# FFN matmuls split into two 64-row halves of the contraction, with paired PSUM accumulators

A Trainium2 kernel in Tile, reviewed for correctness before it was run.

## The reference

~~~python
import jax, jax.numpy as jnp
from jax import lax
import numpy as np
D_MODEL = 1024
BATCH = 1
SEQ = 512
DEPTH = 2
N_HEADS = 16
N_KV_HEADS = 4
HEAD_DIM = 64
GROUP = N_HEADS // N_KV_HEADS
Q_BLOCK = 128
ROPE_THETA = 10000.0
ROPE_HALF = HEAD_DIM // 2
GRID_W = 64
D_RNN = 1024
N_RNN_BLOCKS = 16
RNN_BLOCK = D_RNN // N_RNN_BLOCKS
CONV_W = 4
CONV_PAD = (2, 1)
LRU_C = 8.0
D_FF = 2816
FFN_RESID = 0.5
N_BRANCH = 2
EPS = 1e-6
Q_COLS = N_HEADS * HEAD_DIM
KV_COLS = N_KV_HEADS * HEAD_DIM
IN_COLS = Q_COLS + 2 * KV_COLS + 2 * D_RNN + N_BRANCH * D_MODEL
SPLITS = (Q_COLS, Q_COLS + KV_COLS, Q_COLS + 2 * KV_COLS,
          Q_COLS + 2 * KV_COLS + D_RNN, Q_COLS + 2 * KV_COLS + 2 * D_RNN)
kernel_name = "griffin_gated_gqa_rglru_macaron_encoder"
def rmsnorm(x, g):
    xf = x.astype(jnp.float32)
    y = xf * lax.rsqrt(jnp.mean(xf * xf, axis=-1, keepdims=True) + EPS)
    return (y * g.astype(jnp.float32)).astype(x.dtype)
def swiglu(x, w1, w2):
    gu = x @ w1
    g, u = jnp.split(gu, 2, axis=-1)
    return (jax.nn.silu(g) * u) @ w2
def rope_tables(seq):
    rows = seq // GRID_W
    row = jnp.repeat(jnp.arange(rows, dtype=jnp.int32), GRID_W).astype(jnp.float32)
    col = jnp.tile(jnp.arange(GRID_W, dtype=jnp.int32), rows).astype(jnp.float32)
    inv = ROPE_THETA ** (-jnp.arange(0, ROPE_HALF, 2, dtype=jnp.float32) / ROPE_HALF)
    ang_r = row[:, None] * inv[None, :]
    ang_c = col[:, None] * inv[None, :]
    return (jnp.cos(ang_r)[:, None], jnp.sin(ang_r)[:, None],
            jnp.cos(ang_c)[:, None], jnp.sin(ang_c)[:, None])
def apply_rope(x, tabs):
    cr, sr, cc, sc = tabs
    xf = x.astype(jnp.float32)
    r1, r2, c1, c2 = jnp.split(xf, 4, axis=-1)
    out = jnp.concatenate([r1 * cr - r2 * sr, r2 * cr + r1 * sr,
                           c1 * cc - c2 * sc, c2 * cc + c1 * sc], axis=-1)
    return out.astype(x.dtype)
def block_attention(q, k, v):
    b, s = q.shape[0], q.shape[1]
    nb = s // Q_BLOCK
    scale = HEAD_DIM ** -0.5
    qb = (q * scale).reshape(b, nb, Q_BLOCK, N_KV_HEADS, GROUP, HEAD_DIM).transpose(1, 0, 2, 3, 4, 5)
    def one_block(qi):
        sc = jnp.einsum('bqhgd,bkhd->bhgqk', qi, k).astype(jnp.float32)
        p = jax.nn.softmax(sc, axis=-1)
        return jnp.einsum('bhgqk,bkhd->bqhgd', p.astype(v.dtype), v)
    o = lax.map(one_block, qb)
    return o.transpose(1, 0, 2, 3, 4, 5).reshape(b, s, Q_COLS)
def depthwise_conv(x, w, bias):
    y = lax.conv_general_dilated(x, w[:, None, :], window_strides=(1,), padding=[CONV_PAD],
                                 dimension_numbers=('NWC', 'WIO', 'NWC'),
                                 feature_group_count=D_RNN)
    return y + bias
def _lin_combine(c1, c2):
    a1, b1 = c1
    a2, b2 = c2
    return a1 * a2, a2 * b1 + b2
def rg_lru(x, wa, ba, wx, bx, lam, reverse):
    b, s, _ = x.shape
    xb = x.reshape(b, s, N_RNN_BLOCKS, RNN_BLOCK)
    r = jax.nn.sigmoid((jnp.einsum('bsnc,ncd->bsnd', xb, wa).reshape(b, s, D_RNN) + ba).astype(jnp.float32))
    i = jax.nn.sigmoid((jnp.einsum('bsnc,ncd->bsnd', xb, wx).reshape(b, s, D_RNN) + bx).astype(jnp.float32))
    log_a = -LRU_C * r * jax.nn.softplus(-lam.astype(jnp.float32))
    a = jnp.exp(log_a)
    u = jnp.sqrt(-jnp.expm1(2.0 * log_a)) * (i * x.astype(jnp.float32))
    _, h = lax.associative_scan(_lin_combine, (a, u), axis=1, reverse=reverse)
    return h
def setup_inputs(seed: int = 0) -> dict:
    key = jax.random.key(seed)
    ks = jax.random.split(key, 24)
    f32 = jnp.float32
    def nrm(k, shape, scale):
        return jax.random.normal(k, shape, f32) * scale
    def gain(k, shape):
        return 1.0 + 0.02 * jax.random.normal(k, shape, f32)
    L = DEPTH
    u = jax.random.uniform(ks[16], (L, 2, D_RNN), f32, 0.9, 0.999)
    p = u ** (1.0 / LRU_C)
    lam = jnp.log(p) - jnp.log1p(-p)
    return {
        "x": jax.random.normal(ks[0], (BATCH, SEQ, D_MODEL), f32),
        "ffn1_norm": gain(ks[1], (L, D_MODEL)),
        "ffn1_w1": nrm(ks[2], (L, D_MODEL, 2 * D_FF), D_MODEL ** -0.5),
        "ffn1_w2": nrm(ks[3], (L, D_FF, D_MODEL), D_FF ** -0.5),
        "mix_norm": gain(ks[4], (L, D_MODEL)),
        "w_in": nrm(ks[5], (L, D_MODEL, IN_COLS), D_MODEL ** -0.5),
        "b_gate": nrm(ks[6], (L, N_BRANCH, D_MODEL), 0.01),
        "q_norm": gain(ks[7], (L, HEAD_DIM)),
        "k_norm": gain(ks[8], (L, HEAD_DIM)),
        "w_attn_o": nrm(ks[9], (L, Q_COLS, D_MODEL), Q_COLS ** -0.5),
        "conv_w": nrm(ks[10], (L, CONV_W, D_RNN), CONV_W ** -0.5),
        "conv_b": nrm(ks[11], (L, D_RNN), 0.01),
        "lru_wa": nrm(ks[12], (L, 2, N_RNN_BLOCKS, RNN_BLOCK, RNN_BLOCK), RNN_BLOCK ** -0.5),
        "lru_ba": nrm(ks[13], (L, 2, D_RNN), 0.01),
        "lru_wx": nrm(ks[14], (L, 2, N_RNN_BLOCKS, RNN_BLOCK, RNN_BLOCK), RNN_BLOCK ** -0.5),
        "lru_bx": nrm(ks[15], (L, 2, D_RNN), 0.01),
        "lru_lambda": lam,
        "w_rnn_o": nrm(ks[17], (L, D_RNN, D_MODEL), D_RNN ** -0.5),
        "w_out": nrm(ks[18], (L, D_MODEL, D_MODEL), D_MODEL ** -0.5),
        "ffn2_norm": gain(ks[19], (L, D_MODEL)),
        "ffn2_w1": nrm(ks[20], (L, D_MODEL, 2 * D_FF), D_MODEL ** -0.5),
        "ffn2_w2": nrm(ks[21], (L, D_FF, D_MODEL), D_FF ** -0.5),
    }
def reference(x, ffn1_norm, ffn1_w1, ffn1_w2, mix_norm, w_in, b_gate, q_norm, k_norm,
              w_attn_o, conv_w, conv_b, lru_wa, lru_ba, lru_wx, lru_bx, lru_lambda,
              w_rnn_o, w_out, ffn2_norm, ffn2_w1, ffn2_w2):
    b, s, _ = x.shape
    tabs = rope_tables(s)
    for l in range(DEPTH):
        x = x + FFN_RESID * swiglu(rmsnorm(x, ffn1_norm[l]), ffn1_w1[l], ffn1_w2[l])
        h = rmsnorm(x, mix_norm[l])
        proj = h @ w_in[l]
        q, k, v, xr, yr, gl = jnp.split(proj, SPLITS, axis=-1)
        q = apply_rope(rmsnorm(q.reshape(b, s, N_HEADS, HEAD_DIM), q_norm[l]), tabs)
        k = apply_rope(rmsnorm(k.reshape(b, s, N_KV_HEADS, HEAD_DIM), k_norm[l]), tabs)
        v = v.reshape(b, s, N_KV_HEADS, HEAD_DIM)
        attn = block_attention(q, k, v) @ w_attn_o[l]
        xc = depthwise_conv(xr, conv_w[l], conv_b[l])
        hr = (rg_lru(xc, lru_wa[l, 0], lru_ba[l, 0], lru_wx[l, 0], lru_bx[l, 0], lru_lambda[l, 0], False)
              + rg_lru(xc, lru_wa[l, 1], lru_ba[l, 1], lru_wx[l, 1], lru_bx[l, 1], lru_lambda[l, 1], True))
        rnn = (hr.astype(x.dtype) * jax.nn.gelu(yr)) @ w_rnn_o[l]
        gates = jax.nn.sigmoid(gl.reshape(b, s, N_BRANCH, D_MODEL) + b_gate[l])
        merged = gates[:, :, 0] * attn + gates[:, :, 1] * rnn
        x = x + merged @ w_out[l]
        x = x + FFN_RESID * swiglu(rmsnorm(x, ffn2_norm[l]), ffn2_w1[l], ffn2_w2[l])
    return x
_drawn_inputs = setup_inputs
def setup_inputs(seed=0):
    import zlib
    import numpy as np
    out = dict(_drawn_inputs(seed))
    spreads = {}
    factors = {'ffn1_norm': 4.251,
     'mix_norm': 3.919,
     'b_gate': 8.0,
     'q_norm': 8.0,
     'k_norm': 8.0,
     'lru_ba': 8.0,
     'lru_bx': 8.0,
     'ffn2_norm': 5.348}
    for name, (base, spread) in spreads.items():
        noise = np.random.default_rng([zlib.crc32(name.encode()), seed]).standard_normal(out[name].shape)
        drawn = base * np.exp(spread * noise) if base else spread * noise
        out[name] = __import__('jax').numpy.asarray(drawn.astype(out[name].dtype))
    for name, factor in factors.items():
        out[name] = (out[name] * factor).astype(out[name].dtype)
    return out
~~~

## The kernel before

This version passed the check below.

~~~python
import heapq
from contextlib import ExitStack
import concourse.bass as bass
import concourse.tile as tile
from concourse import mybir
from concourse._compat import with_exitstack
F32 = mybir.dt.float32
F32R = mybir.dt.float32r
F16 = mybir.dt.float16
ACTF = mybir.ActivationFunctionType
ALU = mybir.AluOpType
AX = mybir.AxisListType.X
L = 2
S = 512
D = 1024
KD = D // 128
FF = 2816
KF = FF // 128
NH = 16
NKV = 4
HD = 64
EPS = 1e-6
P_G1, P_GM, P_G2, P_CW, P_CB, P_BA, P_BX, P_LAM, P_BG, P_QN, P_KN = (
    0, 8, 16, 24, 56, 64, 80, 96, 112, 128, 192)
NPRM = 256
GELU_K = 0.7978845608028654
KC = 4
NT = 99
LOAD_AHEAD = 9
SPLIT_AHEAD = 6
PV_LAG = 6
N_LAGS = (4, 2)
G_LAGS = (1, 2, 3, 5, 7)
U_LAGS = (1, 5, 7, 9, 11, 14)
R_LAGS = (1, 2, 5, 1, 2, 6, 9, 13, 15)
GATES_1 = (1, 1, 1, 1, 1, 0, 0, 0)
GATES_2 = (1, 1, 1, 1, 1, 1, 0, 0)
GATES_3 = 1
GATES_4 = 0
AO_AT = 4
Q1_AT = 0
RATES = {"kv": 0.0, "q": 0.33, "xr": 0.33, "gA": 0.33, "gB": 0.33, "yr": 0.33, "lru0": 0.3, "lru1": 0.3, "rnn": 0.6, "aoa": 0.6, "ao": 0.0, "wo": 0.0}
@with_exitstack
def tile_griffin_encoder(
    ctx: ExitStack,
    tc: tile.TileContext,
    xT: bass.AP,
    w1a: bass.AP,
    w2a: bass.AP,
    w1b: bass.AP,
    w2b: bass.AP,
    wqkv: bass.AP,
    wfm: bass.AP,
    wao: bass.AP,
    wro: bass.AP,
    wout: bass.AP,
    lruw: bass.AP,
    prm: bass.AP,
    rope: bass.AP,
    ident: bass.AP,
    outT: bass.AP,
):
    nc = tc.nc
    V, A, G, SP, PE = nc.vector, nc.scalar, nc.gpsimd, nc.sync, nc.tensor
    const = ctx.enter_context(tc.tile_pool(name="const", bufs=1))
    pool = ctx.enter_context(tc.tile_pool(name="pool", bufs=NT))
    smp = ctx.enter_context(tc.tile_pool(name="smp", bufs=8))
    lay = ctx.enter_context(tc.tile_pool(name="lay", bufs=2))
    psp = ctx.enter_context(tc.tile_pool(name="psp", bufs=8, space=bass.MemoryType.PSUM))
    drm = ctx.enter_context(tc.tile_pool(name="drm", bufs=1, space=bass.MemoryType.DRAM))
    count = [0]
    def nm(p):
        count[0] += 1
        return f"{p}{count[0]}"
    def T(p, dtype=F32, shape=(128, 512)):
        return pool.tile(list(shape), dtype, name=nm(p), tag="T")
    def PS():
        return psp.tile([128, 512], F32, name=nm("ps"), tag="ps")
    def sm(p, n=1):
        return smp.tile([128, n], F32, name=nm(p), tag=f"sm{n}")
    def act(out, in_, func, **kw):
        A.activation(out, in_, func, **kw)
    def tt(out, a, b, op):
        V.tensor_tensor(out=out, in0=a, in1=b, op=op)
    def stt(out, a, s, b, op0, op1):
        V.scalar_tensor_tensor(out=out, in0=a, scalar=s, in1=b, op0=op0, op1=op1)
    def gtt(out, a, b, op):
        G.tensor_tensor(out=out, in0=a, in1=b, op=op)
    def gts(out, a, s1, s2, op0=ALU.mult, op1=ALU.mult):
        G.tensor_scalar(out=out, in0=a, scalar1=s1, scalar2=s2, op0=op0, op1=op1)
    def f32(ap):
        return ap.bitcast(F32)
    pend = []
    clock = [0, 0]
    launcher = []
    def later(n, fn):
        clock[1] += 1
        heapq.heappush(pend, (clock[0] + n, clock[1], fn))
    def step():
        clock[0] += 1
        while pend and pend[0][0] <= clock[0]:
            heapq.heappop(pend)[2]()
        for f in launcher:
            f()
    def drain():
        while pend:
            step()
    chunks = []
    KS = {"aoa": (0, KD // 2), "ao": (KD // 2, KD)}
    def add_chunks(w, ka, kb):
        for k0 in range(ka, kb, KC):
            kn = min(KC, kb - k0)
            chunks.append((w[:, k0:k0 + kn, :], kn * 128))
    def ffn_chunks(w1, w2):
        for j in range(KF):
            add_chunks(w1[j], 0, KD)
            add_chunks(w1[KF + j], 0, KD)
        for m in range(KD):
            add_chunks(w2[m], 0, KF)
    mix_ops = [("kv", 0), ("q", 0)]
    gates = [(g, m) for m in range(KD) for g in ("gB", "gA")]
    for c in range(KD):
        mix_ops.append(("xr", c))
        mix_ops += [gates.pop(0) for _ in range(GATES_1[c])]
        if c:
            mix_ops.append(("lru0", c - 1))
        mix_ops += [gates.pop(0) for _ in range(GATES_2[c])]
        if c:
            mix_ops.append(("lru1", c - 1))
        mix_ops.append(("yr", c))
        if c == Q1_AT:
            mix_ops.append(("q", 1))
    mix_ops += [gates.pop(0) for _ in range(GATES_3)]
    mix_ops.append(("lru0", KD - 1))
    mix_ops += [gates.pop(0) for _ in range(GATES_4)]
    mix_ops.append(("lru1", KD - 1))
    mix_ops += gates
    for m in range(KD):
        mix_ops.append(("rnn", m))
        if m >= AO_AT:
            mix_ops.append(("aoa", m - AO_AT))
    mix_ops += [("aoa", m) for m in range(KD - AO_AT, KD)]
    for op in ("ao", "wo"):
        for m in range(KD):
            mix_ops.append((op, m))
    for l in range(L):
        ffn_chunks(w1a[l], w2a[l])
        for op, m in mix_ops:
            if op[:3] == "lru":
                d = int(op[3])
                chunks.append((lruw[l, m, :, 2 * d:2 * d + 2, :], 256))
            elif op in ("kv", "q"):
                for k in range(KD):
                    chunks.append((wqkv[l, 0 if op == "kv" else 1 + m, k], 512))
            else:
                w = {"xr": (wfm, 0), "yr": (wfm, 8), "gA": (wfm, 16), "gB": (wfm, 24),
                     "rnn": (wro, 0), "aoa": (wao, 0), "ao": (wao, 0), "wo": (wout, 0)}[op]
                add_chunks(w[0][l, w[1] + m], *KS.get(op, (0, KD)))
        ffn_chunks(w1b[l], w2b[l])
    loaded = {}
    split = {}
    pos = [0, 0, 0]
    def load_to(n):
        while pos[0] < min(n, len(chunks)):
            ap, cols = chunks[pos[0]]
            t = T("wr")
            dst = t[:, 0:cols]
            if len(ap.shape) == 3:
                dst = dst.rearrange("p (a b) -> p a b", a=ap.shape[1])
            SP.dma_start(out=dst, in_=ap)
            loaded[pos[0]] = t
            pos[0] += 1
    def split_to(n):
        while pos[1] < min(n, len(chunks)):
            ap, cols = chunks[pos[1]]
            wr = loaded.pop(pos[1])[:, 0:cols]
            wht, wlt = T("wh", F32R), T("wl", F32R)
            wh, wl = wht[:, 0:cols], wlt[:, 0:cols]
            act(wh, wr, ACTF.Copy)
            tt(wl, wr, f32(wh), ALU.subtract)
            split[pos[1]] = (wh, wl)
            pos[1] += 1
    def next_w():
        i = pos[2]
        pos[2] += 1
        load_to(i + 1)
        split_to(i + 1)
        load_to(i + 1 + LOAD_AHEAD)
        split_to(i + 1 + SPLIT_AHEAD)
        return split.pop(i)
    def mm3(ps, wh, wl, xh, xl, start, stop):
        PE.matmul(ps, wh, xh, start=start, stop=False)
        PE.matmul(ps, wh, xl, start=False, stop=False)
        PE.matmul(ps, wl, xh, start=False, stop=stop)
    def run(ps, rhs, ka=0, kb=KD):
        for k in range(ka, kb):
            if k % KC == 0:
                wh, wl = next_w()
            sl = slice(k % KC * 128, (k % KC + 1) * 128)
            xh, xl = rhs[k]
            mm3(ps, wh[:, sl], wl[:, sl], xh, xl, k == ka, k == kb - 1)
            if k % 2 == 1:
                step()
    ones = const.tile([128, 128], F32R, name="ones")
    idn = const.tile([128, 128], F32, name="idn")
    tabs = const.tile([128, 2, 4, HD], F32, name="tabs")
    epsb = const.tile([128, 1], F32, name="epsb")
    gsave = drm.tile([2 * KD, 128, S], F32, name="gsave")
    xsave = drm.tile([KD, 128, S], F32, name="xsave")
    x = [None] * KD
    prm_t = {}
    def load_prm(l):
        t = lay.tile([128, NPRM], F32, name=nm("prm"), tag="prm")
        SP.dma_start(out=t, in_=prm[l])
        prm_t[l] = t
    class Norm:
        def __init__(self, l, col):
            self.l, self.col = l, col
            self.h = [None] * KD
            self.acc = None
            self.n = 0
        def add(self, k):
            self.add_h(k)
            self.add_sq(k)
            if k == KD - 1:
                self.close()
        def add_h(self, k):
            g = prm_t[self.l][:, self.col + k:self.col + k + 1]
            hh = T("hh", F32R)
            hl = T("hl", F32R)
            act(hh, x[k], ACTF.Copy, scale=g)
            stt(hl, x[k], g, f32(hh), ALU.mult, ALU.subtract)
            self.h[k] = (hh, hl)
        def add_sq(self, k):
            sq = T("sq")
            act(sq, x[k], ACTF.Square)
            if self.n == 0:
                self.acc = sq
            else:
                gtt(self.acc, self.acc, sq, ALU.add)
            self.n += 1
        def close(self):
            self.ah = T("ah", F32R)
            self.al = T("al", F32R)
            act(self.ah, self.acc, ACTF.Copy)
            tt(self.al, self.acc, f32(self.ah), ALU.subtract)
        def finish(self, tok=False):
            ps = PS()
            PE.matmul(ps, ones, self.ah, start=True, stop=False)
            PE.matmul(ps, ones, self.al, start=False, stop=True)
            std = T("std")
            act(std, ps, ACTF.Sqrt, scale=1.0 / D, bias=epsb)
            r = T("R")
            V.reciprocal(r, std)
            rtok = None
            if tok:
                d3 = T("rd").rearrange("p (t j) -> p t j", t=4)
                tt(d3, r.rearrange("p (t j) -> p t j", t=4), idn.unsqueeze(1).to_broadcast([128, 4, 128]), ALU.mult)
                rtok = sm("rtok", 4)
                V.tensor_reduce(out=rtok, in_=d3, op=ALU.add, axis=AX)
            return r, rtok
    def ffn(norm, on_x, during=None, r_at=0):
        h = norm.h
        at = [None] * KF
        R = [None]
        wait = []
        def evac(fn):
            if R[0] is None:
                wait.append(fn)
            else:
                later(1, fn)
        def evac_g(j, ps, st):
            g = T("g")
            th = T("th")
            w = T("w")
            tt(g, ps, R[0], ALU.mult)
            act(th, g, ACTF.Tanh, scale=0.5)
            st["w"] = w
            later(1, lambda: stt(w, th, 1.0, g, ALU.add, ALU.mult))
        def evac_u(j, ps, st):
            if "w" not in st:
                later(1, lambda: evac_u(j, ps, st))
                return
            u = T("u")
            tt(u, ps, R[0], ALU.mult)
            tt(u, u, st["w"], ALU.mult)
            ah = T("ah", F32R)
            al = T("al", F32R)
            act(ah, u, ACTF.Copy)
            tt(al, u, f32(ah), ALU.subtract)
            at[j] = (ah, al)
        for j in range(KF):
            st = {}
            ps = PS()
            run(ps, h)
            if j == r_at:
                R[0] = norm.finish()[0]
                for i, fn in enumerate(wait):
                    later(1 + 2 * i, fn)
            evac(lambda j=j, ps=ps, st=st: evac_g(j, ps, st))
            ps = PS()
            run(ps, h)
            if j < KF - 1:
                evac(lambda j=j, ps=ps, st=st: evac_u(j, ps, st))
            else:
                evac_u(j, ps, st)
        for m in range(KD):
            ps = PS()
            if m == 1 and during:
                during()
            run(ps, at, 0, KF)
            def fin(m=m, ps=ps):
                stt(x[m], ps, 0.25, x[m], ALU.mult, ALU.add)
                on_x(m)
            if m < KD - 1:
                later(1, fin)
            else:
                fin()
    def layer_vectors(l):
        p = prm_t[l]
        v = {}
        hb = lay.tile([128, 48], F32, name=nm("hb"), tag="hb")
        V.tensor_scalar(out=hb[:, 0:32], in0=p[:, P_BA:P_BA + 32], scalar1=0.5, scalar2=None, op0=ALU.mult)
        V.tensor_scalar(out=hb[:, 32:48], in0=p[:, P_BG:P_BG + 16], scalar1=0.5, scalar2=None, op0=ALU.mult)
        v["hb"] = hb
        lam = p[:, P_LAM:P_LAM + 16]
        w = lay.tile([128, 6, 16], F32, name=nm("sp"), tag="sp")
        y, q, ww, acc, hc, nhc = (w[:, i] for i in range(6))
        act(y, lam, ACTF.Abs)
        act(y, y, ACTF.Exp, scale=-1.0)
        V.tensor_scalar(out=q, in0=y, scalar1=2.0, scalar2=None, op0=ALU.add)
        V.reciprocal(q, q)
        tt(q, y, q, ALU.mult)
        tt(ww, q, q, ALU.mult)
        V.memset(acc, 1.0 / 19)
        for n in range(17, 0, -2):
            tt(acc, acc, ww, ALU.mult)
            V.tensor_scalar(out=acc, in0=acc, scalar1=1.0 / n, scalar2=None, op0=ALU.add)
        tt(acc, acc, q, ALU.mult)
        V.tensor_scalar(out=hc, in0=lam, scalar1=-1.0, scalar2=0.0, op0=ALU.mult, op1=ALU.max)
        stt(hc, acc, 2.0, hc, ALU.mult, ALU.add)
        V.tensor_scalar(out=nhc, in0=hc, scalar1=2.0, scalar2=None, op0=ALU.mult)
        V.tensor_scalar(out=hc, in0=hc, scalar1=-4.0, scalar2=None, op0=ALU.mult)
        v["hc"], v["nhc"] = hc, nhc
        scs = lay.tile([128, 8], F32, name=nm("scs"), tag="scs")
        gsc = T("gsc")
        tb = {}
        for i, (name, col) in enumerate((("q", P_QN), ("k", P_KN))):
            g = p[:, col:col + HD]
            ga = gsc[:, i * 256:i * 256 + HD]
            gl = gsc[:, i * 256 + 64:i * 256 + 128]
            act(ga, g, ACTF.Abs)
            mx = scs[:, i:i + 1]
            V.tensor_reduce(out=mx, in_=ga, op=ALU.max, axis=AX)
            V.tensor_scalar(out=mx, in0=mx, scalar1=1e-30, scalar2=None, op0=ALU.max)
            iv = scs[:, 2 + i:3 + i]
            V.reciprocal(iv, mx)
            V.tensor_scalar(out=gl, in0=g, scalar1=iv, scalar2=1024.0, op0=ALU.mult, op1=ALU.mult)
            cs = T("cs", F32, (128, 2, 4, HD))
            tt(cs[:, 0], tabs[:, 0], gl.unsqueeze(1).to_broadcast([128, 4, HD]), ALU.mult)
            for b in range(2):
                for s_ in range(2):
                    d0 = b * 32 + s_ * 16
                    s0 = b * 32 + (1 - s_) * 16
                    tt(cs[:, 1, :, d0:d0 + 16], tabs[:, 1, :, d0:d0 + 16],
                       gl[:, s0:s0 + 16].unsqueeze(1).to_broadcast([128, 4, 16]), ALU.mult)
            tb[name] = cs
        sc = scs[:, 4:5]
        tt(sc, scs[:, 0:1], scs[:, 1:2], ALU.mult)
        V.tensor_scalar(out=sc, in0=sc, scalar1=0.125 * 2.0 ** -20, scalar2=None, op0=ALU.mult)
        v["sc"] = sc
        v["tb"] = tb
        return v
    def mix(l, norm, v, on_x):
        p = prm_t[l]
        hb, hc, nhc, sc, tb = v["hb"], v["hc"], v["nhc"], v["sc"], v["tb"]
        h = norm.h
        hn = [None] * KD
        def renorm():
            for k in range(KD):
                g = p[:, P_GM + k:P_GM + k + 1]
                t = T("hn")
                hn[k] = [T("hnh", F32R), T("hnl", F32R)]
                def n1(k=k, t=t, g=g):
                    SP.dma_start(out=xsave[k], in_=x[k])
                    stt(t, x[k], g, rr[0], ALU.mult, ALU.mult)
                    x[k] = None
                def n2(k=k, t=t):
                    act(hn[k][0], t, ACTF.Copy)
                def n3(k=k, t=t):
                    tt(hn[k][1], t, f32(hn[k][0]), ALU.subtract)
                for d, f in ((0, n1), (1, n2), (2, n3)):
                    later(N_LAGS[0] + N_LAGS[1] * k + d, f)
        rr = []
        qT = {}
        kT = {}
        vs = {}
        ready = [0]
        def heads(src, n, cs, stack_h, stack_l, dst_T):
            st = {}
            ms = sm("ms", 4 * n)
            def sq_t(t):
                sq = T("sqh")
                act(sq[:, 0:n * HD], src[t], ACTF.Square)
                st["sq", t] = sq
            def red_t(t):
                V.tensor_reduce(out=ms[:, t * n:(t + 1) * n],
                                in_=st.pop(("sq", t))[:, 0:n * HD].rearrange("p (h d) -> p h d", d=HD),
                                op=ALU.add, axis=AX)
            def root():
                rt = sm("rt", 4 * n)
                act(rt, ms, ACTF.Sqrt, scale=1.0 / HD, bias=epsb)
                st["rt"] = rt
            def recip():
                rq = sm("rq", 4 * n)
                V.reciprocal(rq, st["rt"])
                st["rq"] = rq
            def s3(t):
                q3 = src[t].rearrange("p (h d) -> p h d", d=HD)
                tt(q3, q3, st["rq"][:, t * n:(t + 1) * n].unsqueeze(2).to_broadcast([128, n, HD]), ALU.mult)
            def s4(t):
                t2 = T("t2")
                st["t2", t] = t2
                t3 = t2[:, 0:n * HD].rearrange("p (h b s d) -> p h b s d", b=2, s=2, d=16)
                q5 = src[t].rearrange("p (h b s d) -> p h b s d", b=2, s=2, d=16)
                sn = cs[:, 1, t, :].rearrange("p (b s d) -> p b s d", b=2, s=2)
                for s_ in range(2):
                    tt(t3[:, :, :, s_, :], q5[:, :, :, 1 - s_, :],
                        sn[:, :, s_, :].unsqueeze(1).to_broadcast([128, n, 2, 16]), ALU.mult)
                t1 = T("t1")
                st["t1", t] = t1
                tt(t1[:, 0:n * HD].rearrange("p (h d) -> p h d", d=HD), src[t].rearrange("p (h d) -> p h d", d=HD),
                   cs[:, 0, t, :].unsqueeze(1).to_broadcast([128, n, HD]), ALU.mult)
            def s5(t):
                t1 = st["t1", t]
                tt(t1[:, 0:n * HD], t1[:, 0:n * HD], st.pop(("t2", t))[:, 0:n * HD], ALU.add)
            def s6(t):
                stk = T("stk", F16, (128, 1024))
                stack_h(stk, st["t1", t][:, 0:n * HD])
                st["stk", t] = stk
            def s7(t):
                stack_l(st["stk", t], st.pop(("t1", t))[:, 0:n * HD])
            def s8(t):
                dst_T(t, st.pop(("stk", t)))
            for t in range(4):
                later(1 + t, lambda t=t: sq_t(t))
                later(2 + t, lambda t=t: red_t(t))
                for d, f in ((9, s3), (10, s4), (13, s5), (14, s6), (15, s7), (17, s8)):
                    later(d + 3 * t, lambda t=t, f=f: f(t))
            later(7, root)
            later(8, recip)
        def kview(stk, s_):
            return (stk[:].rearrange("p (h c e d) -> p h c e d", c=2, e=2, d=HD),
                    s_.rearrange("p (h d) -> p h d", d=HD).unsqueeze(2).to_broadcast([128, NKV, 2, HD]))
        def qview(stk, s_):
            return (stk[:].rearrange("p (h c d) -> p h c d", c=2, d=HD), s_.rearrange("p (h d) -> p h d", d=HD))
        def stack_h(view):
            def f(stk, s_):
                o, i = view(stk, s_)
                act(o[:, :, 0], i, ACTF.Copy)
            return f
        def stack_l(view):
            def f(stk, s_):
                o, i = view(stk, s_)
                tt(o[:, :, 1], i, o[:, :, 0], ALU.subtract)
            return f
        def trans_k(t, stk):
            kT[t] = T("kT", F16, (128, 8, 128))
            SP.dma_start_transpose(kT[t], stk)
        def trans_q(c, t, stk):
            q = T("qT", F16, (128, 8, 128))
            SP.dma_start_transpose(q, stk)
            qT[c, t] = q
            if t == 3:
                later(2, lambda: ready.__setitem__(0, ready[0] + 16))
        def values(kvt):
            av = []
            def v1():
                for t in range(4):
                    a = T("av", F32R)
                    act(a.rearrange("p (h e d) -> p h e d", e=2, d=HD),
                        kvt[t][:, 256:512].rearrange("p (h d) -> p h d", d=HD).unsqueeze(2).to_broadcast(
                            [128, NKV, 2, HD]), ACTF.Abs)
                    av.append(a)
            def v2():
                ps = PS()
                for t in range(4):
                    PE.matmul(ps, ones, av[t], start=t == 0, stop=t == 3)
                sr = T("sr")
                V.tensor_scalar(out=sr, in0=ps, scalar1=1e-30, scalar2=None, op0=ALU.max)
                tmp = T("tmp")
                tt(tmp.rearrange("p (h j) -> p h j", h=NKV), sr.rearrange("p (h j) -> p h j", h=NKV),
                   idn.unsqueeze(1).to_broadcast([128, NKV, 128]), ALU.mult)
                scol = sm("scol", 4)
                V.tensor_reduce(out=scol, in_=tmp.rearrange("p (h j) -> p h j", h=NKV), op=ALU.add, axis=AX)
                V.tensor_scalar(out=scol, in0=scol, scalar1=2.0 ** -28, scalar2=None, op0=ALU.mult)
                ri = T("ri")
                V.reciprocal(ri[:, 0:256].rearrange("p (h d) -> p h d", d=HD),
                             sr.rearrange("p (h e d) -> p h e d", e=2, d=HD)[:, :, 0])
                vs["col"], vs["ri"] = scol, ri
                vs["h"] = T("vH", F16, (128, 4, 256))
                vs["l"] = T("vL", F16, (128, 4, 256))
            def v3(t):
                vv = kvt[t][:, 256:512]
                tt(vv, vv, vs["ri"][:, 0:256], ALU.mult)
                act(vs["h"][:, t], vv, ACTF.Copy, scale=2.0 ** 14)
                stt(vs["l"][:, t], vv, 2.0 ** 14, vs["h"][:, t], ALU.mult, ALU.subtract)
            later(2, v1)
            later(5, v2)
            for t in range(4):
                later(8 + t, lambda t=t: v3(t))
        units = [(pp, hf, hi) for pp in range(NH // 2) for hf in range(2) for hi in range(2)]
        attn = [None] * KD
        up = [0, 0.0, 0.0]
        pts = {}
        def launch():
            up[1] = min(up[1] + 0.5 * up[2], 1.5)
            while up[1] >= 1.0 and up[0] < min(ready[0], len(units)):
                up[1] -= 1.0
                unit(*units[up[0]])
                up[0] += 1
        def unit(pp, hf, hi):
            head, kv = 2 * pp + hi, pp // 2
            mx, nb, su, ri, rs = (sm("un", 2) for _ in range(5))
            ps, pe = [None, None], [None, None]
            src = []
            def u_sc(ti):
                ps[ti] = PS()
                q = qT[head // 8, 2 * hf + ti]
                for kt in range(4):
                    for j in range(2):
                        PE.matmul(ps[ti][:, kt * 128:(kt + 1) * 128], q[:, head % 8, :], kT[kt][:, 2 * kv + j, :],
                                  start=j == 0, stop=j == 1)
            def u_max(ti):
                V.tensor_reduce(out=mx[:, ti:ti + 1], in_=ps[ti], op=ALU.max, axis=AX)
                if ti == 1:
                    V.tensor_scalar(out=nb, in0=mx, scalar1=sc, scalar2=-1.0, op0=ALU.mult, op1=ALU.mult)
            def u_exp(ti):
                pe[ti] = T("p")
                act(pe[ti], ps[ti], ACTF.Exp, bias=nb[:, ti:ti + 1], scale=sc, accum_out=su[:, ti:ti + 1])
            def u_inv(ti):
                if ti == 0:
                    V.reciprocal(ri, su)
                    V.tensor_scalar(out=rs, in0=ri, scalar1=2.0 ** 14, scalar2=None, op0=ALU.mult)
            def u_hi(ti):
                if ti == 0:
                    src.extend(T("pH", F16, (128, 2, 512)) for _ in range(2))
                gts(src[0][:, ti], pe[ti], ri[:, ti:ti + 1], 2.0 ** 14)
            def u_lo(ti):
                stt(src[1][:, ti], pe[ti], rs[:, ti:ti + 1], src[0][:, ti], ALU.mult, ALU.subtract)
            def u_tr():
                dst = [T("PT", F16, (128, 2, 4, 128)) for _ in range(2)]
                for i in range(2):
                    SP.dma_start_transpose(dst[i].rearrange("p a b c -> p (a b) c"),
                                           src[i].rearrange("p a b -> p (a b)"))
                pts[pp, hf, hi] = dst
            u_sc(0)
            later(1, lambda: u_sc(1))
            for n, f in zip(U_LAGS, (u_max, u_exp, u_inv, u_hi, u_lo)):
                for ti in range(2):
                    later(n + ti, lambda f=f, ti=ti: f(ti))
            later(U_LAGS[5], u_tr)
            if hi == 1:
                later(U_LAGS[5] + PV_LAG, lambda: pv(pp, hf))
        def pv(pp, hf):
            kv = pp // 2
            pt = [pts.pop((pp, hf, hi)) for hi in range(2)]
            po = PS()
            passes = ((vs["h"], 0), (vs["l"], 0), (vs["h"], 1))
            for i, (vv, o) in enumerate(passes):
                for kt in range(4):
                    for hi in range(2):
                        PE.matmul(po[hi * 64:(hi + 1) * 64, 0:256], vv[:, kt, kv * HD:(kv + 1) * HD],
                                  pt[hi][o][:, :, kt, :], start=i == 0 and kt == 0, stop=i == 2 and kt == 3)
            if hf == 0:
                attn[pp] = (T("oH", F32R), T("oL", F32R))
            sl = slice(hf * 256, (hf + 1) * 256)
            def ev():
                act(attn[pp][0][:, sl], po[:, 0:256], ACTF.Copy, scale=vs["col"][:, kv:kv + 1])
            def ev2():
                oh, ol = attn[pp]
                stt(ol[:, sl], po[:, 0:256], vs["col"][:, kv:kv + 1], f32(oh[:, sl]), ALU.mult, ALU.subtract)
            later(1, ev)
            later(2, ev2)
        launcher.append(launch)
        def qkv_chunk(ps, k, src):
            wh, wl = next_w()
            hh, hl = src[k]
            for t in range(4):
                ts_ = slice(t * 128, (t + 1) * 128)
                PE.matmul(ps[t], hh[:, ts_], wh, start=k == 0, stop=False)
                PE.matmul(ps[t], hh[:, ts_], wl, start=False, stop=False)
                PE.matmul(ps[t], hl[:, ts_], wh, start=False, stop=k == KD - 1)
                if t % 2:
                    step()
        def qkv(op, i):
            ps = [PS() for _ in range(4)]
            src = hn if (op, i) == ("q", 1) else h
            for k in range(KD):
                qkv_chunk(ps, k, src)
                if op == "kv" and k == 1:
                    rr.extend(norm.finish(tok=True))
                    renorm()
            q_t = []
            for t in range(4):
                q = T("qkv")
                if src is h:
                    act(q, ps[t], ACTF.Copy, scale=rr[1][:, t:t + 1])
                else:
                    act(q, ps[t], ACTF.Copy)
                q_t.append(q)
            if op == "kv":
                heads([q[:, 0:256] for q in q_t], NKV, tb["k"], stack_h(kview), stack_l(kview), trans_k)
                values(q_t)
            else:
                heads([q[:] for q in q_t], 8, tb["q"], stack_h(qview), stack_l(qview),
                      lambda t, s_: trans_q(i, t, s_))
        rnn = [None] * KD
        rst = {}
        def conv(c, ps):
            st = rst[c] = {}
            xc = T("xc")
            st["xc"] = xc
            def w(j):
                return p[:, P_CW + 4 * c + j:P_CW + 4 * c + j + 1]
            act(xc, ps, ACTF.Identity, scale=w(2), bias=p[:, P_CB + c:P_CB + c + 1])
            def cj(o, i, j):
                stt(xc[:, o], ps[:, i], w(j), xc[:, o], ALU.mult, ALU.add)
            def ch():
                st["xh"] = T("xh", F32R)
                act(st["xh"], xc, ACTF.Copy)
            def cl():
                st["xl"] = T("xl", F32R)
                tt(st["xl"], xc, f32(st["xh"]), ALU.subtract)
            later(1, lambda: cj(slice(2, S), slice(0, S - 2), 0))
            later(1, lambda: cj(slice(1, S), slice(0, S - 1), 1))
            later(2, lambda: cj(slice(0, S - 1), slice(1, S), 3))
            later(3, ch)
            later(4, cl)
        def lru(c, d):
            st = rst[c]
            wh, wl = next_w()
            ps = []
            for g in range(2):
                ps.append(PS())
                sl = slice(g * 128, (g + 1) * 128)
                mm3(ps[g], wh[:, sl], wl[:, sl], st["xh"], st["xl"], True, True)
            step()
            j = d * 8 + c
            def tr():
                for n, q in enumerate(("r", "i")):
                    t = st[q, d] = T("t" + q)
                    act(t, ps[n], ACTF.Tanh, scale=0.5, bias=hb[:, 16 * n + j:16 * n + j + 1])
            def de():
                a, r = T("a"), st["r", d]
                st["a", d] = a
                act(a, r, ACTF.Exp, scale=hc[:, j:j + 1], bias=hc[:, j:j + 1])
                act(r, r, ACTF.Tanh, scale=nhc[:, j:j + 1], bias=nhc[:, j:j + 1])
                stt(st["i", d], st["i", d], 1.0, st["xc"], ALU.add, ALU.mult)
            later(R_LAGS[0], tr)
            later(R_LAGS[1], de)
            if d == 1:
                def rt():
                    for e in range(2):
                        act(st["r", e], st["r", e], ACTF.Sqrt, scale=0.25)
                later(R_LAGS[2], rt)
                recur(c, R_LAGS[2])
        def recur(c, t0):
            st = rst[c]
            def s2(d):
                stt(st["r", d], st["a", d], 1.0, st["r", d], ALU.add, ALU.mult)
            def inp(d):
                gtt(st["i", d], st["i", d], st["r", d], ALU.mult)
            def scan(d):
                o = slice(None, None, -1 if d else 1)
                V.tensor_tensor_scan(out=st["r", d][:, o], data0=st["a", d][:, o], data1=st["i", d][:, o],
                                     initial=0.0, op0=ALU.mult, op1=ALU.add)
            def hsum():
                hr = st["r", 0]
                tt(hr, hr, st["r", 1], ALU.add)
                tt(hr, hr, st["g"], ALU.mult)
            def hh():
                st["rh"] = T("rh", F32R)
                act(st["rh"], st["r", 0], ACTF.Copy)
            def hl():
                rl = T("rl", F32R)
                tt(rl, st["r", 0], f32(st["rh"]), ALU.subtract)
                rnn[c] = (st["rh"], rl)
                rst.pop(c)
            for n, f in zip(R_LAGS[3:], (s2, inp, scan)):
                for e in range(2):
                    later(t0 + n + e, lambda f=f, e=e: f(e))
            for n, f in zip(R_LAGS[6:], (hsum, hh, hl)):
                later(t0 + n, f)
        def gelu(c, ps):
            st = rst[c]
            y2 = T("y2")
            def e1():
                act(y2, ps, ACTF.Square)
            def e2():
                gts(y2, y2, 0.044715, 1.0, ALU.mult, ALU.add)
            def e3():
                tt(y2, y2, ps, ALU.mult)
            def e4():
                act(y2, y2, ACTF.Tanh, scale=GELU_K)
            def e5():
                stt(y2, y2, 1.0, ps, ALU.add, ALU.mult)
                st["g"] = y2
            for n, f in zip(G_LAGS, (e1, e2, e3, e4, e5)):
                later(n, f)
        th = {}
        tm = [None] * KD
        mg = [None] * KD
        def logits(br, m, ps):
            t = T("lg")
            act(t, ps, ACTF.Tanh, scale=0.5, bias=hb[:, 32 + br * 8 + m:33 + br * 8 + m])
            later(4, lambda: SP.dma_start(out=gsave[br * KD + m], in_=t))
        def fetch(br, m):
            if m < KD:
                th[br, m] = T("th")
                SP.dma_start(out=th[br, m], in_=gsave[br * KD + m])
        def ev_rnn(m, ps):
            t = th.pop((1, m))
            stt(t, t, 1.0, ps, ALU.add, ALU.mult)
            tm[m] = t
        aa = [None] * KD
        def ev_aoa(m, ps):
            aa[m] = T("aa")
            act(aa[m], ps, ACTF.Copy, scale=2.0)
        def ev_ao(m, ps):
            t = th.pop((0, m))
            a = aa[m]
            stt(a, ps, 2.0, a, ALU.mult, ALU.add)
            stt(t, t, 1.0, a, ALU.add, ALU.mult)
            if m < KD - 1:
                gtt(t, t, tm[m], ALU.add)
            else:
                tt(t, t, tm[m], ALU.add)
            mg[m] = (T("mh", F32R), T("ml", F32R))
            def hi():
                act(mg[m][0], t, ACTF.Copy)
            def lo():
                tt(mg[m][1], t, f32(mg[m][0]), ALU.subtract)
            if m < KD - 1:
                later(2, hi)
                later(3, lo)
            else:
                hi()
                lo()
        def ev_wo(m, ps):
            stt(x[m], ps, 0.25, x[m], ALU.mult, ALU.add)
            on_x(m)
        evac = {"xr": conv, "yr": gelu, "gB": lambda m, ps: logits(1, m, ps),
                "gA": lambda m, ps: logits(0, m, ps), "rnn": ev_rnn, "aoa": ev_aoa, "ao": ev_ao, "wo": ev_wo}
        for op, m in mix_ops:
            up[2] = RATES[op]
            if op[:3] == "lru":
                lru(m, int(op[3]))
                continue
            if op in ("kv", "q"):
                qkv(op, m)
                continue
            if m == 0 and op in ("rnn", "ao"):
                while pend and (rst if op == "rnn" else True):
                    if op == "ao":
                        up[2] = 1.0
                    step()
                for k in range(2):
                    fetch(1 if op == "rnn" else 0, k)
            if op == "ao" and m == 0:
                launcher.pop()
            if op == "wo" and m == 0:
                for k in range(KD):
                    x[k] = T("x")
                    SP.dma_start(out=x[k], in_=xsave[k])
            if op in ("rnn", "ao"):
                fetch(1 if op == "rnn" else 0, m + 2)
            ps = PS()
            run(ps, {"rnn": rnn, "aoa": attn, "ao": attn, "wo": mg}.get(op, hn), *KS.get(op, (0, KD)))
            if m == KD - 1 and op in ("ao", "wo"):
                evac[op](m, ps)
            else:
                later(1, lambda op=op, m=m, ps=ps: evac[op](m, ps))
    with tc.manual_schedule():
        V.memset(f32(ones), 1.0)
        V.memset(epsb, EPS)
        warm = const.tile([128, 1], F32, name="warm")
        act(warm, epsb, ACTF.Tanh)
        load_prm(0)
        for k in range(KD):
            x[k] = T("x")
        norm = Norm(0, P_G1)
        for k in range(KD):
            SP.dma_start(out=x[k], in_=xT[k])
            if k in (0, 3, 6):
                load_to(pos[0] + 1)
        load_to(5)
        for k in range(KD):
            norm.add_h(k)
            if k in (0, 3, 7):
                split_to(pos[1] + 1)
        split_to(4)
        for k in range(KD):
            later(1 + k, lambda k=k: norm.add_sq(k))
        later(18, norm.close)
        later(30, lambda: SP.dma_start(out=tabs, in_=rope))
        later(30, lambda: SP.dma_start(out=idn, in_=ident))
        for l in range(L):
            nmix = Norm(l, P_GM)
            vecs = {}
            ffn(norm, nmix.add, lambda: vecs.update(layer_vectors(l)), 0 if l else 2)
            nf = Norm(l, P_G2)
            if l + 1 < L:
                load_prm(l + 1)
            mix(l, nmix, vecs, nf.add)
            if l + 1 < L:
                norm = Norm(l + 1, P_G1)
                ffn(nf, norm.add)
            else:
                ffn(nf, lambda m: SP.dma_start(out=outT[m], in_=x[m]))
        drain()
def _layout(inputs):
    import numpy as np
    i = {k: np.asarray(v) for k, v in inputs.items()}
    def mtiles(w):
        l, k, m = w.shape
        return w.reshape(l, k // 128, 128, m // 128, 128).transpose(0, 3, 2, 1, 4)
    def vec(v):
        l = v.shape[0]
        return v.reshape(l, -1, 128).transpose(0, 2, 1)
    nl = i["w_in"].shape[0]
    w_in = i["w_in"]
    kv = w_in[:, :, 1024:1536]
    qkv = np.stack([kv, w_in[:, :, 0:512], w_in[:, :, 512:1024]], 1)
    qkv = qkv.reshape(nl, 3, 8, 128, 512)
    lw = np.zeros((nl, 8, 128, 4, 128), w_in.dtype)
    for d in range(2):
        for g, w in enumerate((i["lru_wa"], i["lru_wx"])):
            for b in range(2):
                lw[:, :, b * 64:(b + 1) * 64, 2 * d + g, b * 64:(b + 1) * 64] = w[:, d, b::2]
    cw = i["conv_w"].reshape(nl, 4, 8, 128).transpose(0, 3, 2, 1).reshape(nl, 128, 32)
    rep = lambda a: np.broadcast_to(a[:, None, :], (nl, 128, a.shape[-1]))
    prm = np.concatenate([
        vec(i["ffn1_norm"]), vec(i["mix_norm"]), vec(i["ffn2_norm"]), cw, vec(i["conv_b"]),
        vec(i["lru_ba"]), vec(i["lru_bx"]), vec(i["lru_lambda"]), vec(i["b_gate"]),
        rep(i["q_norm"]), rep(i["k_norm"])], 2)
    f4 = np.float32
    row = np.repeat(np.arange(8), 64).astype(f4)
    col = np.tile(np.arange(64), 8).astype(f4)
    inv = (f4(10000.0) ** (-np.arange(0, 32, 2, dtype=f4) / f4(32))).astype(f4)
    ar, ac = row[:, None] * inv, col[:, None] * inv
    cr, sr, cc, sc = np.cos(ar), np.sin(ar), np.cos(ac), np.sin(ac)
    rope = np.stack([np.concatenate([cr, cr, cc, cc], 1), np.concatenate([-sr, sr, -sc, sc], 1)])
    rope = rope.reshape(2, 4, 128, 64).transpose(2, 0, 1, 3).astype(f4)
    out = {
        "xT": i["x"][0].T.reshape(8, 128, 512),
        "w1a": mtiles(i["ffn1_w1"]), "w2a": mtiles(i["ffn1_w2"]),
        "w1b": mtiles(i["ffn2_w1"]), "w2b": mtiles(i["ffn2_w2"]),
        "wqkv": qkv, "wfm": mtiles(w_in[:, :, 1536:]),
        "wao": mtiles(i["w_attn_o"]), "wro": mtiles(i["w_rnn_o"]), "wout": mtiles(i["w_out"]),
        "lruw": lw, "prm": prm, "rope": rope, "ident": np.eye(128, dtype=f4),
    }
    return {k: np.ascontiguousarray(v) for k, v in out.items()}
def kernel(**inputs):
    import numpy as _np
    import concourse.bacc as _bacc
    import concourse.tile as _tile
    from concourse import mybir as _mybir
    from concourse.bass_utils import run_bass_kernel_spmd as _run
    nc = _bacc.Bacc("TRN2", target_bir_lowering=False, num_devices=1)
    arrays, args = {}, []
    for name, a in _layout(inputs).items():
        arrays[f"in_{name}_dram"] = a
        args.append(nc.dram_tensor(f"in_{name}_dram", a.shape, _mybir.dt.from_np(a.dtype), kind="ExternalInput").ap())
    args.append(nc.dram_tensor("out_0_dram", (8, 128, 512), _mybir.dt.float32, kind="ExternalOutput").ap())
    with _tile.TileContext(nc) as tc:
        tile_griffin_encoder(tc, *args)
    r = _run(nc, [arrays], core_ids=[0])
    o = r.results[0]["out_0_dram"].reshape(1024, 512)
    return _np.ascontiguousarray(o.T)[None]
~~~

## The change

The change makes the FFN matmuls use the PE array as two row tiles. `run2` cuts each 128-deep contraction into partitions 0-63 and 64-127 and accumulates each half in its own PSUM tile, so that neighbouring matmuls use different row groups and different banks and can overlap. The evacuations add the two halves: `evac_g` and `evac_u` copy one half to SBUF through ScalarE and add the other on VectorE, and `fin` folds both halves into the residual. The mixer keeps the full-height `run`.

~~~diff
--- before.py
+++ after.py
@@ -200,8 +200,21 @@
             xh, xl = rhs[k]
             mm3(ps, wh[:, sl], wl[:, sl], xh, xl, k == ka, k == kb - 1)
             if k % 2 == 1:
                 step()
+    def run2(ps, rhs, ka=0, kb=KD):
+        for k in range(ka, kb):
+            if k % KC == 0:
+                wh, wl = next_w()
+            sl = slice(k % KC * 128, (k % KC + 1) * 128)
+            xh, xl = rhs[k]
+            for i, (w, xx) in enumerate(((wh, xh), (wh, xl), (wl, xh))):
+                for r in range(2):
+                    rows = slice(64 * r, 64 * r + 64)
+                    PE.matmul(ps[r], w[rows, sl], xx[rows, :], start=k == ka and i == 0,
+                              stop=k == kb - 1 and i == 2)
+            if k % 2 == 1:
+                step()
     ones = const.tile([128, 128], F32R, name="ones")
     idn = const.tile([128, 128], F32, name="idn")
     tabs = const.tile([128, 2, 4, HD], F32, name="tabs")
     epsb = const.tile([128, 1], F32, name="epsb")
@@ -272,46 +285,53 @@
         def evac_g(j, ps, st):
             g = T("g")
             th = T("th")
             w = T("w")
-            tt(g, ps, R[0], ALU.mult)
+            t = T("t")
+            act(t, ps[1], ACTF.Copy)
+            tt(g, ps[0], t, ALU.add)
+            tt(g, g, R[0], ALU.mult)
             act(th, g, ACTF.Tanh, scale=0.5)
             st["w"] = w
             later(1, lambda: stt(w, th, 1.0, g, ALU.add, ALU.mult))
         def evac_u(j, ps, st):
             if "w" not in st:
                 later(1, lambda: evac_u(j, ps, st))
                 return
             u = T("u")
-            tt(u, ps, R[0], ALU.mult)
+            t = T("t")
+            act(t, ps[1], ACTF.Copy)
+            tt(u, ps[0], t, ALU.add)
+            tt(u, u, R[0], ALU.mult)
             tt(u, u, st["w"], ALU.mult)
             ah = T("ah", F32R)
             al = T("al", F32R)
             act(ah, u, ACTF.Copy)
             tt(al, u, f32(ah), ALU.subtract)
             at[j] = (ah, al)
         for j in range(KF):
             st = {}
-            ps = PS()
-            run(ps, h)
+            ps = (PS(), PS())
+            run2(ps, h)
             if j == r_at:
                 R[0] = norm.finish()[0]
                 for i, fn in enumerate(wait):
                     later(1 + 2 * i, fn)
             evac(lambda j=j, ps=ps, st=st: evac_g(j, ps, st))
-            ps = PS()
-            run(ps, h)
+            ps = (PS(), PS())
+            run2(ps, h)
             if j < KF - 1:
                 evac(lambda j=j, ps=ps, st=st: evac_u(j, ps, st))
             else:
                 evac_u(j, ps, st)
         for m in range(KD):
-            ps = PS()
+            ps = (PS(), PS())
             if m == 1 and during:
                 during()
-            run(ps, at, 0, KF)
+            run2(ps, at, 0, KF)
             def fin(m=m, ps=ps):
-                stt(x[m], ps, 0.25, x[m], ALU.mult, ALU.add)
+                for r in range(2):
+                    stt(x[m], ps[r], 0.25, x[m], ALU.mult, ALU.add)
                 on_x(m)
             if m < KD - 1:
                 later(1, fin)
             else:
~~~

## The check

The check is the build for the chip, then a run in the instruction-level simulator with its race detector on. The run must end, and the outputs must be finite and agree with the reference within bounds. The ways it can end:

A. it passes
B. a data race: two accesses to the same memory (SBUF, PSUM or DRAM) that nothing orders, a PSUM bank conflict among them
C. a semaphore race: a wait that different increments can meet, or an increment or clear that is not ordered with a wait and can change what the wait sees
D. deadlock or hang: instructions wait on each other for ever, whether the build finds the cycle, the simulator stops, or the run times out
E. NaN or inf turns up in an output or on the way
F. wrong values: finite, but they differ from the reference by more than the check allows
G. a read of memory that was never written or still holds another tile's data, or an access out of bounds
H. the build refuses the kernel: no space, an operand or instruction that the hardware rules do not allow, or a check of the builder such as low-precision accumulation
I. the chip stops the program with an error

## The review, before the run

**PSUM slots (least trusted).** `psp` has `bufs=8` and one tag, and each [128, 512] fp32 tile fills a bank, so the pool is all of PSUM. The change doubles what an FFN output holds: `ps = (PS(), PS())`.

The first FFN is called with `0 if l else 2`, so `r_at` is 2 in layer 0. Until `R[0]` is set, `evac` only does `wait.append(fn)`, and no reader of these tiles is emitted. The tiles are first written in this order:
- j=0: g takes 1-2, u takes 3-4.
- j=1: g takes 5-6, u takes 7-8.
- j=2: g takes 9-10.
- `norm.finish()` takes 11.

Before the change this was five tiles plus one for `finish`, six of eight. Now the first matmul of j=2 wants a ninth slot while the first eight are all unread.

Can a slot come free? The first reader of tile 2 is `act(t, ps[1], ACTF.Copy)`. On ScalarE it stands after `act(std, ps, ACTF.Sqrt, ...)` from `finish`. That Sqrt needs the `ones` matmuls, which stand on PE after all of j=2's g run. That run begins with the write that waits for a slot. VectorE closes the same circle: `tt(g, ps[0], t, ALU.add)` stands behind `V.reciprocal(r, std)`.

The new reads of PSUM no longer need `R[0]` as data. The body is under `tc.manual_schedule()`, however, and the `later` and `step` lags make sense only if emitted order is kept. The wait is then a cycle over slots, which the build should report.

`norm.close` is set by `later(18, ...)`. Each run makes four steps, so it fires inside j=2's g run. This is why `r_at` is 2, and lowering it alone would need `close` moved too.

**Other FFN calls.** With `r_at=0` only the first g pair and `finish` are live, three banks. After that `later(1)` evacuates in the next run, so about four are live. The w2 loop also holds two pairs. These fit.

**Bank conflicts.** Row tile 0 always writes `ps[0]` and row tile 1 always `ps[1]`, which are different banks. This respects the rule on the Trainium skill's PSUM page that different row tiles must not write one bank at once. Reads by ScalarE and VectorE are ordered after `stop` by tile dependencies.

**Accumulation flags.** `start=k == ka and i == 0` fires once per half, each half in its own bank. `stop=k == kb - 1 and i == 2` is the last matmul of each half. No group clears another's bits.

**Operands.** `w[rows, sl]` and `xx[rows, :]` both start at partition 0 or 64, and the output covers all 128 partitions. The skill's TensorE page allows row positions at multiples of 32. Whether the builder restricts float32r at 64 rows is not shown, so a little doubt remains.

**VectorE inputs.** `tt(g, ps[0], t, ALU.add)` takes one PSUM tensor and one from SBUF, which is legal; adding two PSUM tensors directly would not be. `fin` reads one PSUM half per `stt`.

**SBUF slots.** At the end of the w1 phase there are x 8, h 16, `at` up to 44, split weights about 14, raw weights 3 and R 1, about 86 in all. The short-lived g, th, w, u and the new `t` bring it to the low 90s of 99. This is safe.

**Weight stream.** `run2` calls `next_w()` at the same `k % KC == 0` points as `run`, so the chunk order holds, including the 22-deep w2 contraction.

**Numerics.** The halves sum to the same three-product result in fp32. `fin` applies 0.25 to each half, which equals 0.25 of the sum. The `R[0]` multiply moved after the add and is equivalent.

Chances: A 5%, B 2%, C 1%, D 81%, E 1%, F 2%, G 2%, H 5%, I 1%.

Forecast: D

## The result

The version deadlocked.

~~~text
DeadlockException: Deadlock detected!
Tile ps87_447 (needed by I-455, InstMatmult from kernel.py::213) is waiting for a slot of tag 'ps' of pool 'psp' (bufs=8); all of that tag's slots are held by ps39_160, ps40_161, ps59_249, ps60_250, ps71_323, ps72_324, ps79_385, ps80_386.
If the tiles on a line above must be live at the same time, raise bufs= for their tag or give some of them another tag.
  line 896, in kernel: with _tile.TileContext(nc) as tc:
~~~

## The repair

A later version passed the same check. Against the failing version:

~~~diff
--- before.py
+++ after.py
@@ -822,13 +822,13 @@
         split_to(4)
         for k in range(KD):
             later(1 + k, lambda k=k: norm.add_sq(k))
-        later(18, norm.close)
+        later(10, norm.close)
         later(30, lambda: SP.dma_start(out=tabs, in_=rope))
         later(30, lambda: SP.dma_start(out=idn, in_=ident))
         for l in range(L):
             nmix = Norm(l, P_GM)
             vecs = {}
-            ffn(norm, nmix.add, lambda: vecs.update(layer_vectors(l)), 0 if l else 2)
+            ffn(norm, nmix.add, lambda: vecs.update(layer_vectors(l)), 0 if l else 1)
             nf = Norm(l, P_G2)
             if l + 1 < L:
                 load_prm(l + 1)
~~~

## Which parts matter

Each of these was run through the same check:

- only the part of the repair at lines 825 to 825 (from `later(18, norm.close)`) of the failing version: deadlocked, as before

## Why

**The fault.** The change makes each FFN output take two PSUM tiles, `ps = (PS(), PS())`, while layer 0's first FFN still defers every evacuation until j=2 through `0 if l else 2`. Pool `psp` has `bufs=8`, and each tile fills one bank.

**Identifying the tiles.** The name counter gives each tile's place.
- Before the FFN it counts 1 `prm`, 8 `x`, 5 `wr`, 16 `hh`/`hl` and 8 `wh`/`wl`, which is 38. So j=0's g pair is ps39 and ps40.
- The g run then takes 18 names: 6 `wr`, 8 `wh`/`wl` and 4 `sq`. So j=0's u pair is ps59 and ps60.
- The u run takes 10 names: 2 `wr`, 4 `wh`/`wl` and 4 `sq`. So j=1's g pair is ps71 and ps72.
- Each later run takes 6 names, since `add_sq` is finished at clock 8. This gives ps79 and ps80 for j=1's u pair, and ps87 as the first tile of j=2's g pair.

These are the eight holders and the waiter in the message. `kernel.py::213` is the `PE.matmul` in `run2`.

**Order of events.** In code order the holders are written first, in j=0 and j=1. The waiter, the first matmul of j=2's g run, comes next. Only after that run come `norm.finish()` and the loop that queues `later(1 + 2 * i, fn)`, so every reader of the eight tiles follows the waiter.

The first reader, `act(t, ps[1], ACTF.Copy)`, stands behind `finish`'s Sqrt on ScalarE. The Sqrt needs the `ones` matmuls, which stand behind the waiter on PE. The waiter needs a slot that only those readers can release.

Before the change the same span needed five tiles plus one for `finish`, six of eight.

**The repair.** The line that lowers the demand is `ffn(norm, nmix.add, lambda: vecs.update(layer_vectors(l)), 0 if l else 1)`. Three pairs are held when `finish` runs, so six tiles plus one makes seven. The u pair of j=1 then takes the free slot and the one that `finish`'s tile gives back after the Sqrt. Its run's first step, clock 13, emits the evacuations of both g pairs, so j=2 finds banks.

The run with only `later(10, norm.close)` deadlocked, so moving `close` alone does not help. That line is still a companion. With `r_at` 1, `finish` is called after clock 12 and reads `self.ah`, which only `close` sets. At `later(18, ...)` it would not exist yet, and tracing should fail with a missing attribute (not run). At clock 10 it is set, and `add_sq` has ended at clock 8.

This is a cure. The paired accumulators stay, and the number of unread tiles falls within the eight banks.

**Not settled.** The message lists holders but prints no cycle. The readers do not need `R[0]` to read PSUM, so the cycle rests on emitted order being kept. Whether the engine queues or the allocator's walk in code order closes it is not shown.

## On a chip

The build stopped, so no program reached a chip. The Trainium skill's PSUM page gives eight banks per partition, so the ninth unread tile has no place there either. If this order were run with honest waits, PE would be expected to wait for ever; that is inferred from the code and was not run.

## The review in hindsight

The review was right in letter and cause. The deciding step was to list the tiles in order of first write up to "j=2: g takes 9-10." and set that against `bufs=8` and the deferred `wait.append(fn)`. It then placed the readers behind `finish` on ScalarE and VectorE. The holders and the waiter in the message match that list.

It also foresaw that lowering `r_at` needs `norm.close` moved, which the repair does.

One small flaw is the sentence "This is why `r_at` is 2". The code shows only that 18 and 2 fit together. `add_sq` ends at clock 8, so `close` could run earlier, as the repair's `later(10, norm.close)` shows.

## What to carry to other kernels

When a change doubles the PSUM tiles per output, recount the live tiles at the place where evacuation is deferred the longest, not only in the steady loop. List tiles in order of first write until the first reader is emitted, include helper tiles such as a norm's, and compare with the eight banks. If the cure is to evacuate earlier, check that what the evacuation needs is produced by then; here the earlier `close` alone still deadlocked, and the passing version moved both it and the evacuation point.
